# A change to a kernel

A Trainium2 kernel in Tile. Each change is traced through the code before it is run; then its result is given, and at the end why.

## The inputs

From the reference program:

~~~python
D_MODEL = 1024
BATCH = 1
SEQ = 256
DEPTH = 1
GRID_W = 64
CTX_LEN = 256
MLA_HEADS = 8
MLA_Q_RANK = 256
MLA_KV_RANK = 256
MLA_NOPE = 64
MLA_ROPE = 32
MLA_V = 64
MLA_SCALE = (MLA_NOPE + MLA_ROPE) ** -0.5
Q_BLOCK = 128
RET_HEADS = 4
RET_DK = 128
RET_DV = 128
RET_CHUNK = 128
D_FF = 2816
CONV_WIDTH = 3
ROPE_BASE = 10000.0
EPS = 1e-6
MLA_WIDTH = MLA_HEADS * MLA_V
RET_WIDTH = RET_HEADS * RET_DV
MIX_WIDTH = MLA_WIDTH + RET_WIDTH
IN_SIZES = (MLA_Q_RANK, MLA_KV_RANK, MLA_ROPE, RET_HEADS * RET_DK, RET_HEADS * RET_DK, RET_WIDTH, RET_WIDTH)
IN_SPLITS = tuple(int(v) for v in np.cumsum(IN_SIZES)[:-1])
IN_COLS = int(sum(IN_SIZES))
DEPTH_2 = 2
N_A_LAYERS = DEPTH_2 // 2
N_B_LAYERS = DEPTH_2 - N_A_LAYERS
CHUNK = 128
GMLP_WIDTH = 2 * D_MODEL
GMLP_GROUPS = 16
GMLP_GROUP_DIM = GMLP_WIDTH // GMLP_GROUPS
N_HEADS = 16
HEAD_DIM = D_MODEL // N_HEADS
FFN_HIDDEN = -(-8 * D_MODEL // (3 * 256)) * 256
_drawn_inputs = setup_inputs
def setup_inputs(seed=0):
    out = dict(first_inputs(seed))
    for name, value in second_inputs(seed + 1).items():
        if name != "x":
            out[name + "_2"] = value
    return out
def setup_inputs(seed=0):
    import zlib
    import numpy as np
    out = dict(_drawn_inputs(seed))
    spreads = {}
    factors = {'g_norm1': 8.0,
     'g_q': 8.0,
     'w_uq': 2.672,
     'g_kv': 8.0,
     'g_ret': 8.0,
     'g_norm2': 8.0,
     'conv_b': 8.0,
     'g_final': 2.728,
     'ada_b_2': 2.688,
     'pre_mix_g_2': 3.007,
     'post_ffn_g_2': 2.966,
     'a_b_in_2': 64.0,
     'a_ln_g_2': 56.347,
     'a_ln_b_2': 64.0,
     'kv_ada_b_2': 8.0,
     'kv_norm_g_2': 4.241,
     'k_norm_g_2': 8.0,
     'b_q_norm_g_2': 7.738,
     'post_mix_g_2': 5.688,
     'a_b_s_2': 7.993}
    for name, (base, spread) in spreads.items():
        noise = np.random.default_rng([zlib.crc32(name.encode()), seed]).standard_normal(out[name].shape)
        drawn = base * np.exp(spread * noise) if base else spread * noise
        out[name] = __import__('jax').numpy.asarray(drawn.astype(out[name].dtype))
    for name, factor in factors.items():
        out[name] = (out[name] * factor).astype(out[name].dtype)
    return out
~~~

## The kernel

This version passes the check below. Parts that the changes do not touch are left out, as marked.

~~~python
from collections import deque
from contextlib import ExitStack
import numpy as np
import concourse.bass as bass
import concourse.tile as tile
from concourse import mybir
F32 = mybir.dt.float32
F32R = mybir.dt.float32r
BF16 = mybir.dt.bfloat16
AF = mybir.ActivationFunctionType
ALU = mybir.AluOpType
AX = mybir.AxisListType
P = 128
D = 1024
KD = 8
T = 256
EPS = 1e-6
DFF = 2816
KF = 22
MLA_SCALE = 96.0 ** -0.5
NEG = -1.0e30
U4 = 1056
WMAX = 1040
R_RAW = 5
R_W = 7
L_W = 5
TAIL = 4
HEAD = 3
SPLIT_W = 4
SPLIT_J = 4
CUT = 2
V_SHARE = 0.93
V_LAG = 0.5
V_BACK = 3000
V_FORE = 6000
V_STEP = 600
A_LAG = 2
N_U4 = 18
N_U2 = 6
N_A = 3
ORDER = (
    "gt1", "B_f1", "A_f1", "B_m0", "A_m0", "B_f02", "gt2", "A_f02", "g_m0", "B_kv", "A_kv", "B_m1", "A_m1", "g_f0",
    "B_f12", "A_f12", "g_m1", "g_f1",
)
PACE = dict(
    rq=3, b=7, rk=12, rv=14, rg=15, uq=15, ukv=16, wo=29, fa0=30, fg0=35, fa1=38, fg1=41, fa2=43, fg2=45, dn=64, v0=64,
    v1=65, u0=67, u1=71, ao=80, sg00=86, su00=92, sg01=98, su01=105, sg02=109, su02=113, dn0=126, vf=127, k=131, q=135,
    g=139, fo=140, sg10=141, su10=142, sg11=143, su11=144, sg12=144, su12=144, dn1=144,
)
_COLS = [
    ("c", 1024), ("c_ctx", 1024), ("c_2", 1024), ("g_norm1", 1024), ("b_ada", 6144),
    ("g_norm2", 1024), ("pre_mix_g_2", 2048), ("pre_ffn_g_2", 2048), ("ada_b_2", 12288),
    ("kv_norm_g_2", 1024), ("kv_ada_b_2", 2048), ("g_q", 256), ("g_kv", 256),
    ("conv_w", 3 * 2 * DFF), ("conv_b", 2 * DFF), ("a_b_in_2", 4096), ("a_ln_g_2", 2048),
    ("a_ln_b_2", 2048),
]
_COFF = {}
_n = 0
for _name, _len in _COLS:
    _COFF[_name] = _n
    _n += _len // P
NPACK = _n
def _consts():
    p = np.arange(P)
# ... lines 65 to 71 stand in the diff
        return pos.astype(np.float32)[:, None] * inv.astype(np.float32)[None, :]
    def tables(ang):
        c, s = np.cos(ang.astype(np.float64)), np.sin(ang.astype(np.float64))
        return (np.concatenate([c, c], -1).astype(np.float32), np.concatenate([-s, s], -1).astype(np.float32))
    cr, sr = tables(angles(t // 64, 16))
    cc, sc = tables(angles(t % 64, 16))
    cos_ax = np.concatenate([cr, cc], -1)
    sin_ax = np.concatenate([sr, sc], -1)
    cos_rt, sin_rt = tables(angles(t, 128))
    def tt(a):
        return a.reshape(2, P, -1).transpose(1, 0, 2).reshape(P, -1)
    expo = np.stack([t + 1.0, 256.0 - t, 255.0 - t, t * 1.0], -1).astype(np.float32)
    cb = np.concatenate([tt(cos_ax), tt(sin_ax), tt(cos_rt), tt(sin_rt), tt(expo)], axis=1)
    diff = (t[None, :] - t[:, None]).astype(np.float32)
    e1 = tt(np.maximum(diff, 0.0))
    e2 = tt(np.maximum(-diff, 0.0))
    cc_ = np.concatenate([e1, e2], axis=1)
    return ca, np.ascontiguousarray(cb), np.ascontiguousarray(cc_)
class Ledger:
    def __init__(self, engine, load):
        self.engine, self.load = engine, load
    def __getattr__(self, name):
        f = getattr(self.engine, name)
        def op(out, *args, **kw):
            src = args[0] if name in ("reduce_sum", "reduce_max", "bn_stats") else out
            n = 1
            for d in src.shape[1:]:
                n *= d
            self.load["vector"] += 60 + 1.05 * n * (0.6 if name in ("tensor_scalar", "tensor_copy") else 1)
            return f(out, *args, **kw)
        return op
class Core:
    def __init__(self, nc, load):
        self.nc, self.vector = nc, Ledger(nc.vector, load)
    def __getattr__(self, name):
        return getattr(self.nc, name)
class FT:
    def __init__(self, b, nk, name):
        n = (nk + 3) // 4
        self.b, self.nk, self.name = b, nk, name
        self.hu = Units(b, name + "h", n)
        self.lu = Units(b, name + "l", n)
    def hi(self, k):
        return self.hu[k // 4][:, k % 4]
    def lo(self, k):
        return self.lu[k // 4][:, k % 4]
class Units:
    def __init__(self, b, name, n):
        self.b, self.name, self.u = b, name, [None] * n
    def __getitem__(self, j):
        if self.u[j] is None:
            self.u[j] = self.b.u4([P, 4, T], F32R, f"{self.name}{j}")
        return self.u[j]
class Modulate:
    def __init__(self, b, ps, q, tt, A, B, ft):
        self.b, self.ps, self.q, self.A, self.B, self.ft = b, ps, q, A, B, ft
        self.sl = slice(tt * P, (tt + 1) * P)
        self.h = b.u2([P, 4, P], F32, "h32")
    def values(self, js, eng):
        nc = self.b.nc
        for j in js:
            k = 4 * self.q + j
            src, A, B = self.ps[:, j * P : (j + 1) * P], self.A[:, k : k + 1], self.B[:, k : k + 1]
            if eng is nc.scalar:
                nc.scalar.activation(self.h[:, j], src, AF.Identity, bias=B, scale=A)
            else:
                nc.vector.tensor_scalar(self.h[:, j], src, A, B, op0=ALU.mult, op1=ALU.add)
    def his(self, j0, j1):
        self.b.nc.scalar.copy(self.ft.hu[self.q][:, j0:j1, self.sl], self.h[:, j0:j1])
    def los(self, j0, j1):
        hi = self.ft.hu[self.q].bitcast(F32)[:, j0:j1, self.sl]
        self.b.nc.vector.tensor_tensor(self.ft.lu[self.q][:, j0:j1, self.sl], self.h[:, j0:j1], hi, op=ALU.subtract)
    def parts(self, j0, j1):
        self.his(j0, j1)
        self.los(j0, j1)
class Gated:
    gate = None
    direct = True
    def __init__(self, b, tt, ps):
        self.b, self.nc, self.ps = b, b.nc, ps
        self.x = b.x[:, tt]
        self.g = b.need(self.gate)
        self.ss = b.st(2, "ss")
# ... lines 155 to 161 left out
    def scale(self):
# ... lines 163 to 176 left out
class Normed(Gated):
    direct = False
    def early(self, b):
        if b == 0:
            self.ys = self.b.st(2, "yss")
        self.b.sumsq(self.ys[:, b : b + 1], self.ps[b], 1.0 / 32.0)
        super().early(b)
    def scale(self):
# ... lines 185 to 188 left out
class Final(Gated):
    def early(self, b):
        super().early(b)
        if b == 0:
            self.t2 = self.b.u4([P, D], F32, "xg")
            self.s2 = self.b.st(2, "ss2")
# ... lines 195 to 199 left out
    def scale(self):
# ... lines 201 to 205 left out
    def norm(self):
        nc, b = self.nc, self.b
        e, q = b.st(1, "fe"), b.st(1, "fq")
# ... lines 209 to 216 left out
class Builder:
    def __init__(self, tc, ins, out, ctx):
# ... lines 219 to 224 left out
        self.cp = pool("const", 1)
# ... lines 226 to 244 left out
        self.after = None
# ... lines 246 to 251 left out
    def st(self, n, name):
        self.uid += 1
        return self.ps_.tile([P, n], F32, tag="st", name=f"{name}_{self.uid}")
# ... lines 255 to 257 left out
    def const(self, shape, dt, name):
        return self.cp.tile(shape, dt, tag=name, name=name)
# ... lines 260 to 266 left out
    def tr(self, out, in_, n=P):
        self.load["tensor"] += 107
        self.nc.tensor.transpose(out, in_, self.ident[:n, :n])
    def rsqrt(self, ss, n, name):
        nc = self.nc
        e = self.st(n, name + "e")
        nc.gpsimd.tensor_scalar(e, ss, EPS, None, op0=ALU.add)
        r = self.st(n, name + "r")
        nc.gpsimd.tensor_tensor(r, e, self.mhalf[:, :n], op=ALU.pow)
        return r
    def sumsq(self, acc, src, scale):
        n = src.free_size() if callable(src.free_size) else src.free_size
        self.nc.scalar.activation(self.junk[:, :n], src, AF.Square, scale=scale, accum_out=acc)
# ... lines 280 to 353 left out
        after, self.after = self.after, None
# ... lines 355 to 396 left out
    def gemm_b(self, ft, nk, nm, name, pre=None, spread=None):
        ps = [self.bank(f"{name}{j}") for j in range((nm + 1) // 2)]
        k = 0
        while k < nk:
# ... lines 401 to 404 left out
            for j, (wh, wl) in enumerate(ws):
                kk = k + j
                for m in range(nm):
# ... lines 408 to 427 left out
        def add(name, w, c0, s, kind, b=None, gain=None, brow=None):
# ... lines 429 to 491 left out
        nc = self.nc
        gi, k, raw, _ = self.araws.popleft()
        name, w, c0, s, kind, b, gain, brow = self.groups[gi]
        sv = self.sil[:, k, s : s + 1]
        if k == 0:
            waiting = [j for j in self.jobs if j[1] is not None]
            if len(waiting) == 2:
                self.jobs.remove(waiting[0])
                waiting[0][2]()
            self.acc = self.pacc.tile([P, D], F32, tag="acc", name=f"acc_{name}")
            nc.vector.tensor_scalar(self.acc, raw, sv, None, op0=ALU.mult)
        else:
            nc.vector.scalar_tensor_tensor(self.acc, raw, sv, self.acc, op0=ALU.mult, op1=ALU.add)
        if k == 7:
            acc = self.acc
            if kind == "gate":
                self.gates[name], row = self.gates[name]
                nc.vector.tensor_tensor(acc[0:1, :], acc[0:1, :], row, op=ALU.add)
            self.jobs.append([7, name, lambda: self.finish_ada(gi, acc)])
        self.n_calc = 8 * gi + k + 1
    def run_jobs(self, free=True, force=None):
        for j in list(self.jobs):
            j[0] -= 1
            if (j[0] <= 0 and (free or j[1] is None)) or force is not None and force == j[1]:
                self.jobs.remove(j)
                j[2]()
    def fill(self, n):
        for j in [j for j in self.jobs if j[1] is not None][:n]:
            self.jobs.remove(j)
            j[2]()
    def finish_ada(self, gi, acc):
        nc = self.nc
        name, w, c0, s, kind, b, gain, brow = self.groups[gi]
        if kind == "gate":
            gt = self.gates[name]
            for h in range(2):
                ps = self.bank("gps")
                self.mm(ps, self.ones, acc[:, h * 512 : (h + 1) * 512], True, True)
                o = gt[:, h * 512 : (h + 1) * 512]
                if gain is None:
                    nc.scalar.copy(o, ps)
                else:
                    nc.vector.tensor_tensor(o, ps, o, op=ALU.mult)
            return
        col = self.st(8, "col")
        for q in range(2):
            ps = self.x_transpose(acc, q)
            for m in range(4):
                nc.scalar.activation(self.junk[:, :P], ps[:, m * P : (m + 1) * P], AF.Copy,
                                     accum_out=col[:, 4 * q + m : 4 * q + m + 1])
        v = self.const([P, 8], F32, f"v_{name}")
        nc.vector.tensor_tensor(v, col, self.pk[:, b : b + 8], op=ALU.add)
        if kind == "sc":
            nc.vector.scalar_tensor_tensor(v, v, 1.0, self.pk[:, gain : gain + 8], op0=ALU.add, op1=ALU.mult)
        self.vec[name] = v
    def need(self, name):
        gi = [g[0] for g in self.groups].index(name)
        while self.n_calc < 8 * (gi + 1):
            if not self.araws:
                self.pump_load()
            self.pump_calc()
        self.run_jobs(force=name)
        return self.vec.get(name) if name in self.vec else self.gates[name]
    def x_transpose(self, xs, q):
        ps = self.bank("xt")
        for j in range(4):
            k = 4 * q + j
            self.tr(ps[:, j * P : (j + 1) * P], xs[:, k * P : (k + 1) * P])
        return ps
    def split(self, ft, k, n, src):
        self.split_hi(ft, k, n, src)
        self.split_lo(ft, k, n, src)
    def split_hi(self, ft, k, n, src):
        u, o = k // 4, k % 4
        self.nc.scalar.copy(ft.hu[u][:, o : o + n], src)
    def split_lo(self, ft, k, n, src):
        u, o = k // 4, k % 4
        self.nc.vector.tensor_tensor(ft.lu[u][:, o : o + n], src, ft.hu[u].bitcast(F32)[:, o : o + n], op=ALU.subtract)
    def start(self):
        nc, i = self.nc, self.i
# ... lines 572 to 579 stand in the diff
        nc.gpsimd.memset(self.mhalf, -0.5)
        self.junk = self.const([P, D], BF16, "junk")
        self.sil = self.const([P, 8, 3], F32, "sil")
        nc.scalar.activation(self.sil, pk[:, 0:24].rearrange("p (s k) -> p k s", s=3), AF.Silu)
        ps = [self.bank(f"ada{b}") for b in range(3)]
        acc = [self.u4([P, 768], F32, "acc0") for _ in range(2)]
        rows = self.u4([2, D], F32, "arow0"), self.u4([2, 512], F32, "arow1")
        un = [[None, None], [None, None]]
        xs = {}
        def stats(a, src):
            ss = self.st(1, "ss")
            self.sumsq(ss, src, 1.0 / 32.0)
            r = self.rsqrt(ss, 1, "rs")
            xs[a] = self.u4([P, D], F32, "xs")
            nc.scalar.activation(xs[a], src, AF.Copy, scale=r)
        def trans(a):
            for q in range(2):
                if a % 2 == 0:
                    un[a // 2][q] = self.u4([P, 4, T], F32, "xsT")
                p_ = self.x_transpose(xs[a], q)
                t0 = (a % 2) * P
                nc.scalar.copy(un[a // 2][q][:, :, t0 : t0 + P], p_.rearrange("p (k t) -> p k t", k=4))
        for k in range(8):
            raw = [self.raw() for _ in range(2)]
            for z in range(2):
                nc.sync.dma_start(raw[z][:, :D], i["w_ada"][k * P : (k + 1) * P, z * D : (z + 1) * D])
            if k == 1:
                for t in range(2):
                    nc.sync.dma_start(self.x[:, t], i["x"][t * P : (t + 1) * P, :])
                nc.sync.dma_start(ca, i["ca"])
                nc.sync.dma_start(pk[:, 24:], i["pack"][:, 24:])
            for s in range(2):
                if k == 0:
                    nc.vector.tensor_scalar(acc[s], raw[1][:, 256:1024], self.sil[:, k, s : s + 1], None, op0=ALU.mult)
                else:
                    nc.vector.scalar_tensor_tensor(acc[s], raw[1][:, 256:1024], self.sil[:, k, s : s + 1], acc[s],
                                                   op0=ALU.mult, op1=ALU.add)
            for b in range(3):
                n = 256 if b == 2 else 512
                self.mm(ps[b][0:2, :n], self.sil[:, k, 0:2], raw[b // 2][:, (b % 2) * 512 : (b % 2) * 512 + n], k == 0, k == 7)
                if k == 7:
                    o = rows[b // 2][:, (b % 2) * 512 : (b % 2) * 512 + n]
                    (nc.vector.tensor_copy if b == 1 else nc.scalar.copy)(o, ps[b][0:2, :n])
            if k in (2, 3):
                stats(k - 2, self.x[:, k - 2])
            if k in (3, 4):
                trans(k - 3)
        pt = self.bank("adaT")
        for s in range(2):
            for m in range(6):
                c = 2 * (10 + m) + s
                self.mm(pt[:, c : c + 1], acc[s][:, m * P : (m + 1) * P], self.ones[:, 0:1], True, True)
        for m in range(10):
            self.tr(pt[:, 2 * m : 2 * m + 2], rows[m // 8][:, (m % 8) * P : (m % 8 + 1) * P], 2)
        self.ahead(1)
        v = self.const([P, 2, 2, 8], F32, "v_start")
        b0, g0 = _COFF["b_ada"], _COFF["g_norm1"]
        nc.vector.tensor_tensor(
            v, pt[:, :32].rearrange("p (v k s) -> p s v k", v=2, s=2),
            pk[:, b0 : b0 + 16].rearrange("p (v k) -> p v k", v=2).unsqueeze(1).to_broadcast([P, 2, 2, 8]),
            op=ALU.add)
        nc.vector.scalar_tensor_tensor(
            v[:, :, 1], v[:, :, 1], 1.0, pk[:, g0 : g0 + 8].unsqueeze(1).to_broadcast([P, 2, 8]),
            op0=ALU.add, op1=ALU.mult)
        fts = [FT(self, 8, "hx"), FT(self, 8, "hc")]
        def pair(s, k):
            u_ = un[s][k // 4]
            for j in range(k % 4, k % 4 + 2):
                kk = k - k % 4 + j
                nc.vector.tensor_scalar(u_[:, j], u_[:, j], v[:, s, 1, kk : kk + 1], v[:, s, 0, kk : kk + 1],
                                        op0=ALU.mult, op1=ALU.add)
            self.split(fts[s], k, 2, u_[:, k % 4 : k % 4 + 2])
        def context():
            ctx = [self.u4([P, D], F32, f"ctx{t}") for t in range(2)]
            for t in range(2):
                nc.sync.dma_start(ctx[t], i["ctx"][t * P : (t + 1) * P, :])
            return [lambda t=t: stats(2 + t, ctx[t]) for t in range(2)] + [lambda t=t: trans(2 + t) for t in range(2)]
        return fts, pair, context
    def rope(self, dst, src, cos, sin, nh, w, name):
        nc = self.nc
# ... lines 660 to 663 left out
        c_b = cos.unsqueeze(1).to_broadcast([P, nh, n]) if nh > 1 else cos.unsqueeze(1)
# ... lines 665 to 669 left out
        for z in range(2):
            s_ = sn[:, :, z].unsqueeze(1)
            if nh > 1:
                s_ = s_.to_broadcast([P, nh, g, w])
            nc.vector.tensor_tensor(b5[:, :, :, z], s5[:, :, :, 1 - z], s_, op=ALU.mult)
        nc.vector.tensor_tensor(dst, a, t2.rearrange("p (h n) -> p h n", h=nh), op=ALU.add)
    def mixer1(self, hx, hc, pair, context):
# ... lines 677 to 680 left out
        heads = lambda p_: p_.rearrange("p (h n) -> p h n", h=4)
        flat = lambda p_: p_.rearrange("p h n -> p (h n)")
# ... lines 683 to 695 left out
        cax = self.const([P, 144], F32, "cax")
# ... lines 697 to 703 left out
        lg = self.const([P, 8], F32, "lg")
# ... lines 705 to 718 left out
        ss = self.st(6, "lss")
# ... lines 720 to 722 left out
        kpe = self.const([P, 4, 32], F32, "kpe")
# ... lines 724 to 730 left out
        def low_scale():
            rl = box["rl"]
            for a in range(4):
                pe = lok[a // 2][:, a % 2, 256:288].unsqueeze(1)
# ... lines 735 to 774 left out
        dec = self.const([P, 2, 4, 4], F32, "dec")
        self.lns = self.const([P, 1], F32, "lns")
# ... lines 777 to 789 left out
        def decays():
            nc.gpsimd.memset(self.lns, float(np.log(P ** -0.5)))
            nc.scalar.activation(lg, lg, AF.Exp)
# ... lines 793 to 796 left out
            nc.scalar.activation(dec, dec, AF.Exp)
# ... lines 798 to 801 left out
        def decay_masks(z):
# ... lines 803 to 806 left out
            nc.scalar.activation(dm[z], dm[z], AF.Exp, bias=self.lns)
# ... lines 808 to 852 left out
        def gn_1(t):
            mv = self.st(8, "rmv")
            for h in range(4):
                b6 = self.st(6, "rbn")
# ... lines 857 to 908 left out
        for a in range(4):
            nc.gpsimd.tensor_copy(k96[a][:, :, 64:96], kpe[:, a : a + 1].to_broadcast([P, 8, 32]))
# ... lines 911 to 939 left out
        def stage_s(u):
            h, t = divmod(u, 2)
            SB[u] = s_ = self.bank("sc")
            self.mm(s_, kq[h][:, 512 + t * P : 512 + (t + 1) * P], kq[h][:, :512], True, True)
        def stage_m(u):
            mx = MX[u] = self.st(1, "mx")
            nc.vector.reduce_max(mx, SB[u], axis=AX.X)
            nc.vector.tensor_scalar(mx, mx, -MLA_SCALE, None, op0=ALU.mult)
        def stage_e(u):
            p_ = SP[u] = self.u2([P, 512], F32, "P")
            sm = SM[u] = self.st(1, "sm")
            nc.scalar.activation(p_, SB.pop(u), AF.Exp, bias=MX.pop(u), scale=MLA_SCALE, accum_out=sm)
        def stage_n(u):
            p_, sm = SP[u], SM.pop(u)
            nc.vector.reciprocal(sm, sm)
            nc.vector.tensor_scalar(p_, p_, sm, None, op0=ALU.mult)
        def stage_p(u):
# ... lines 957 to 960 left out
            p_ = SP.pop(u)
            for a in range(4):
                self.tr(pp[:, a * P : (a + 1) * P], p_[:, a * P : (a + 1) * P])
# ... lines 964 to 1008 left out
    def rsqrt2(self, ss, name):
        nc = self.nc
        e = self.st(1, name + "e")
        nc.gpsimd.tensor_scalar(e, ss[:, 0:1], EPS, None, op0=ALU.add)
        nc.gpsimd.tensor_tensor(e, e, ss[:, 1:2], op=ALU.add)
        r = self.st(1, name + "r")
        nc.gpsimd.tensor_tensor(r, e, self.mhalf[:, 0:1], op=ALU.pow)
        return r
    def residual(self, ft, nk, name, upd, mods, pre=None, spread=None, split=False):
# ... lines 1018 to 1028 left out
        if mods is None:
            for tt in range(2):
                u[tt].early(0)
                u[tt].early(1)
                u[tt].scale()
# ... lines 1034 to 1041 left out
        u[0].scale()
# ... lines 1043 to 1050 left out
        nc.scalar.activation(xs[0][:, 512:], src[:, 512:], AF.Copy, scale=r)
        u[1].early(1)
        u[1].scale()
# ... lines 1054 to 1068 left out
        else:
# ... lines 1070 to 1088 left out
            nc.scalar.activation(xs[1][:, 512:], src[:, 512:], AF.Copy, scale=r)
# ... lines 1090 to 1158 left out
    def conv_ffn(self, h):
# ... lines 1160 to 1163 left out
        def conv_mid(dst, ps, f):
            for m in range(2):
                c = cw + nt + f + m
                nc.scalar.activation(dst[:, m], ps[:, m * T : (m + 1) * T], AF.Identity,
                                     bias=pk[:, cbias + f + m : cbias + f + m + 1], scale=pk[:, c : c + 1])
# ... lines 1169 to 1174 left out
        for c0, w in self.ffn_widths():
            nm = w // P
            f0 = c0 // P
            av = [self.u4([P, 4, T], F32, "fav") for _ in range((nm + 3) // 4)]
# ... lines 1179 to 1185 left out
            else:
                pa = self.gemm_b(h, 8, nm, "fa", spread=7)
                self.skew(nm // 2, lambda j, pair=pair, pa=pa, f0=f0: conv_mid(pair(j), pa[j], f0 + 2 * j),
                          lambda j, pair=pair, pa=pa, f0=f0: conv_sides(pair(j), pa[j], f0 + 2 * j))
            pg = self.gemm_b(h, 8, nm, "fg", spread=7)
# ... lines 1191 to 1204 left out
            self.skew(nm // 2, f1, f2, f3, f4, f5, f6)
        return hid
    def swiglu(self, h):
        nc = self.nc
        hid = FT(self, KF, "hid")
        for c0, w in self.ffn_widths():
            nm = w // P
            f0 = c0 // P
            gv = [self.u4([P, 4, T], F32, "sgv") for _ in range((nm + 3) // 4)]
# ... lines 1214 to 1218 left out
            else:
                pg = self.gemm_b(h, 8, nm, "sg", spread=7)
                for j in range(nm // 2):
                    self.bg.append(lambda j=j, f=fg, pg=pg: f(j, pg[j]))
            pu = self.gemm_b(h, 8, nm, "su", spread=7)
# ... lines 1224 to 1230 left out
            self.skew(nm // 2, fu, fh, fl)
        return hid
    def gmlp_prep(self):
# ... lines 1234 to 1241 left out
        def mask(j, q):
            sl = slice(4 * q, 4 * q + 4)
            nc.gpsimd.tensor_tensor(ws[j][:, sl], ws[j][:, sl], self.m01.unsqueeze(1).to_broadcast([P, 4, P]), op=ALU.mult)
# ... lines 1245 to 1256 left out
    def gmlp(self, h):
# ... lines 1258 to 1266 left out
        bn = [self.st(24, f"vbn{t}") for t in range(2)]
# ... lines 1268 to 1287 left out
        def ln_1(t):
            mv = self.st(2, "vmv")
            nc.vector.bn_aggr(mv, bn[t].rearrange("p (q s) -> p q s", s=6))
            mvr[t] = mv, self.rsqrt(mv[:, 1:2], 1, "vrs")
        def ln_2(t):
            mv, r = mvr[t]
            for j in range(2):
                nc.vector.tensor_scalar(v[t][j], v[t][j], mv[:, 0:1], r, op0=ALU.subtract, op1=ALU.mult)
        lg, bo = _COFF["a_ln_g_2"], _COFF["a_b_in_2"]
        gd = [self.u4([P, 4, T], F32, "gd") for _ in range(4)]
        def gate(g):
            dst = gd[g // 4][:, g % 4 : g % 4 + 2]
            ps = self.bank("sg")
            for z in range(2):
                for t in range(2):
                    self.mm(ps[:, z * T + t * P : z * T + (t + 1) * P],
                            v[t][(g + z) // 8][:, ((g + z) % 8) * P : ((g + z) % 8 + 1) * P],
                            self.wsT[(g + z) // 8][:, (g + z) % 8], True, True)
            for z in range(2):
                nc.vector.scalar_tensor_tensor(
                    dst[:, z].rearrange("p (n t) -> p n t", n=2),
                    ps[:, z * T : (z + 1) * T].rearrange("p (n t) -> p n t", n=2),
                    pk[:, lg + g + z : lg + g + z + 1],
                    self.t2[(g + z) // 8][:, (g + z) % 8].unsqueeze(1).to_broadcast([P, 2, P]),
                    op0=ALU.mult, op1=ALU.add)
        y = FT(self, 16, "y")
        def u_evac(j, ps):
            us = {}
            def pair(m):
                g = 8 * j + 2 * m
                return g, gd[g // 4][:, g % 4 : g % 4 + 2]
            def u1(m):
                g, _ = pair(m)
                us[m] = self.u2([P, 2, T], F32, "u")
                for z in range(2):
                    nc.scalar.activation(us[m][:, z], ps[m][:, z * T : (z + 1) * T], AF.Gelu_apprx_tanh,
                                         bias=pk[:, bo + g + z : bo + g + z + 1])
            def u2(m):
                g, a = pair(m)
                nc.vector.tensor_tensor(a, a, us.pop(m), op=ALU.mult)
            def u3(m):
                g, a = pair(m)
                self.split_hi(y, g, 2, a)
            def u4(m):
                g, a = pair(m)
                self.split_lo(y, g, 2, a)
            self.skew(4, u1, u2, u3, u4)
        for f in (ln_1, ln_2):
            for t in range(2):
                bg(lambda f=f, t=t: f(t))
        for g in range(0, 16, 2):
            bg(lambda g=g: self.defer(3, lambda: gate(g)))
        ps = self.gemm_b(h, 8, 8, "u0")
        u_evac(0, ps)
        ps = self.gemm_b(h, 8, 8, "u1")
        u_evac(1, ps)
        return y
    def fox(self, hkv, hq):
        nc, i = self.nc, self.i
        gk = self.const([P, 2, 64], F32, "gkq")
        nc.sync.dma_start(gk[:, 0], i["k_norm_g_2"].partition_broadcast(P).rearrange("q o n -> q (o n)"))
        nc.sync.dma_start(gk[:, 1], i["b_q_norm_g_2"].partition_broadcast(P).rearrange("q o n -> q (o n)"))
        fb = self.const([P, 16], F32, "fb")
        nc.sync.dma_start(fb, i["kv_b_f_2"].partition_broadcast(P).rearrange("q o n -> q (o n)"))
        bg = self.bg.append
        hr = {}
        def hn_1(ps, key):
            ss = self.st(16, "hss")
            for b in range(2):
                sq = self.u2([P, 8, 64], F32, "hsq")
                nc.scalar.activation(sq.rearrange("p h n -> p (h n)"), ps[b], AF.Square, scale=0.125)
                nc.vector.reduce_sum(ss[:, 8 * b : 8 * b + 8], sq, axis=AX.X)
            hr[key] = self.rsqrt(ss, 16, "hrs")
        def hn_2(ps, key, dst, gain):
            r = hr[key]
            for b in range(2):
                o = dst[:, 8 * b : 8 * b + 8, :64]
                nc.vector.tensor_tensor(o, ps[b].rearrange("p (h n) -> p h n", h=8),
                                        r[:, 8 * b : 8 * b + 8].unsqueeze(2).to_broadcast([P, 8, 64]), op=ALU.mult)
                if gain:
                    nc.vector.tensor_tensor(o, o, gk[:, 0].unsqueeze(1).to_broadcast([P, 8, 64]), op=ALU.mult)
        both = lambda f: [(f, 0, (0, 1)), (f, 1, (0, 1))]
        three = lambda f: [(f, 0, (0, 1, 2)), (f, 1, (0, 1, 2))]
        psv = self.gemm_a(three(hkv), 8, [(0, 384), (384, 384), (768, 272)], "vf", head=HEAD, tail=3, spread=6)
# ... lines 1372 to 1378 stand in the diff
            nc.scalar.copy(vf[:, 384:768], psv[t][1][:, :384])
# ... lines 1380 to 1386 stand in the diff
            nc.vector.tensor_scalar(w, z, 1.0, None, op0=ALU.add)
            nc.vector.tensor_scalar(d, w, -1.0, None, op0=ALU.add)
            nc.vector.tensor_tensor(d, z, d, op=ALU.subtract)
            nc.vector.reciprocal(r, w)
            nc.vector.tensor_tensor(d, d, r, op=ALU.mult)
            nc.scalar.activation(w, w, AF.Ln)
            nc.vector.tensor_tensor(w, w, d, op=ALU.add)
            nc.vector.tensor_scalar(lf, lf, 0.0, None, op0=ALU.min)
            nc.vector.tensor_tensor(lf, lf, w, op=ALU.subtract)
        def cumsum():
            pd = self.bank("dc")
            self.mm(pd[:, 0:16], self.m01, lf[:, 0:16], True, True)
            self.mm(pd[:, 16:32], self.m01, lf[:, 16:32], True, False)
            self.mm(pd[:, 16:32], self.ones, lf[:, 0:16], False, True)
            for t in range(2):
                dt_ = pd[:, 16 * t : 16 * t + 16].unsqueeze(2)
                nc.vector.tensor_copy(qa[t][:, :, 64:65], dt_)
                nc.vector.tensor_scalar(ka[t][:, :, 65:66], dt_, -1.0, None, op0=ALU.mult)
                nc.gpsimd.memset(qa[t][:, :, 65:66], 1.0)
                nc.gpsimd.memset(ka[t][:, :, 64:65], 1.0)
        def gains():
            nc.vector.tensor_scalar(gk[:, 0], gk[:, 0], 0.125, None, op0=ALU.mult)
            nc.vector.tensor_tensor(gk[:, 0], gk[:, 0], gk[:, 1], op=ALU.mult)
        bg(lambda: (logsig(), gains(), self.defer(5, cumsum)))
        psk = self.gemm_a(both(hkv), 8, [(0, 512), (512, 512)], "k")
        for t in range(2):
            bg(lambda t=t: hn_1(psk[t], ("k", t)))
        for t in range(2):
            bg(lambda t=t: hn_2(psk[t], ("k", t), ka[t], True))
        psq = self.gemm_a(both(hq), 8, [(0, 512), (512, 512)], "q")
        for t in range(2):
            bg(lambda t=t: hn_1(psq[t], ("q", t)))
        for t in range(2):
            bg(lambda t=t: hn_2(psq[t], ("q", t), qa[t], False))
        gf = [self.u4([P, 4, T], F32, f"gf{j}") for j in range(2)]
        oF = FT(self, 8, "of")
        kq, SP, SM, PT, pv, SB, MX, PB = ({} for _ in range(8))
        def stage_t(h):
            b = self.bank("fT")
            for t in range(2):
                self.tr(b[:66, t * P : (t + 1) * P], ka[t][:, h])
                self.tr(b[:66, T + t * P : T + (t + 1) * P], qa[t][:, h])
            t_ = self.u2([66, 512], F32, "fkq")
            (nc.vector.tensor_copy if h % 4 == 0 else nc.scalar.copy)(t_, b[:66, :])
            kq[h] = t_
        def stage_s(h):
            t_ = kq.pop(h)
            s_ = SB[h] = self.bank("fs")
            self.mm(s_[:, 0:P], t_[:, T : T + P], t_[:, 0:P], True, True)
# ... lines 1436 to 1453 stand in the diff
            nc.vector.tensor_scalar(p_[:, 0:P], p_[:, 0:P], sm[:, 0:1], None, op0=ALU.mult)
            nc.vector.tensor_scalar(p_[:, P : 3 * P], p_[:, P : 3 * P], sm[:, 1:2], None, op0=ALU.mult)
        def stage_p(h):
            p_ = SP.pop(h)
            b = PB[h] = self.bank("fPT")
            for j in range(3):
                self.tr(b[:, j * P : (j + 1) * P], p_[:, j * P : (j + 1) * P])
        def stage_q(h):
            t_ = PT[h] = self.u4([P, 384], F32, "fPTs")
            nc.scalar.copy(t_, PB.pop(h)[:, :384])
        def stage_v(h):
            if h % 4 == 0:
                pv[h // 4] = self.bank("fpv")
            b = pv[h // 4]
            pr = (h % 4) // 2
            rows = slice((h % 2) * 64, (h % 2) * 64 + 64)
            t_ = PT.pop(h)
            self.mm(b[rows, pr * T : (pr + 1) * T], vv[0][:, h], t_[:, 0:T], True, False)
            self.mm(b[rows, pr * T + P : (pr + 1) * T], vv[1][:, h], t_[:, T:384], False, True)
        def stage_w(q):
            g = gf[q // 2][:, 2 * (q % 2) : 2 * (q % 2) + 2]
            nc.vector.tensor_tensor(g, g, pv[q].rearrange("p (m t) -> p m t", m=2), op=ALU.mult)
            self.split(oF, 2 * q, 2, g)
        psg = self.gemm_b(hq, 8, 8, "g")
        self.flush_bg()
        stage_t(0)
        for j in range(4):
            nc.scalar.activation(gf[j // 2][:, 2 * (j % 2) : 2 * (j % 2) + 2], psg[j].rearrange("p (m t) -> p m t", m=2), AF.Sigmoid)
        for h in range(1, 4):
            stage_t(h)
        for h in range(3):
            stage_s(h)
            stage_m(h)
            stage_e(h)
        stage_t(4)
        stage_n(0)
        stage_n(1)
        for h in range(16):
            stage_p(h)
            if h + 3 < 16:
                stage_s(h + 3)
            if h >= 5 and h % 4 == 1:
                stage_w(h // 4 - 1)
            if h + 3 < 16:
                stage_m(h + 3)
            stage_q(h)
            if h + 3 < 16:
                stage_e(h + 3)
            if h + 2 < 16:
                stage_n(h + 2)
            if h >= 1:
                stage_v(h - 1)
            if h + 5 < 16:
                stage_t(h + 5)
        stage_v(15)
        stage_w(3)
        return oF
    def build(self):
        nc, i = self.nc, self.i
        w = i["w_in"]
        plan = self.plan
        for name, c0, wd in (("rq", 544, 512), ("b", 0, 544), ("rk", 1056, 512), ("rv", 1568, 512), ("rg", 2080, 512)):
            plan(name, w, 0, 8, c0, wd)
        plan("uq", i["w_uq"], 0, 2, 0, 768)
        plan("ukv", i["w_ukv"], 0, 2, 0, 1024)
        plan("wo", i["w_out"], 0, 8, 0, 1024)
        for j, (c0, wd) in enumerate(self.ffn_widths()):
            plan(f"fa{j}", i["w_up"], 0, 8, c0, wd)
            plan(f"fg{j}", i["w_up"], 0, 8, DFF + c0, wd)
        plan("dn", i["w_down"], 0, 22, 0, 1024)
        for name, c0 in (("v0", 2048), ("v1", 3072), ("u0", 0), ("u1", 1024)):
            plan(name, i["a_w_in_2"], 0, 8, c0, 1024)
        plan("ao", i["a_w_out_2"], 0, 16, 0, 1024)
        def plan_ffn(l):
            gu = i["ffn_w_gu_2"][l]
            for j, (c0, wd) in enumerate(self.ffn_widths()):
                plan(f"sg{l}{j}", gu, 0, 8, c0, wd)
                plan(f"su{l}{j}", gu, 0, 8, DFF + c0, wd)
            plan(f"dn{l}", i["ffn_w_down_2"][l], 0, 22, 0, 1024)
        plan_ffn(0)
# ... lines 1534 to 1573 left out
def _arrays(inputs):
    f = lambda n: np.ascontiguousarray(inputs[n])
# ... lines 1576 to 1579 left out
    for name, n in (("c", 0), ("c_ctx", 0), ("c_2", 0)) + tuple(_COLS[3:]):
        cols.append(np.asarray(inputs[name]).reshape(-1, P).T)
    out["pack"] = np.ascontiguousarray(np.concatenate(cols, axis=1))
# ... lines 1583 to 1593 left out
    out["a_wsT_2"] = np.ascontiguousarray(np.asarray(inputs["a_w_s_2"])[0].transpose(2, 0, 1)).reshape(P, 2048)
# ... lines 1595 to 1597 left out
    out["ca"], out["cb"], out["cc"] = _consts()
    return {n: np.ascontiguousarray(a) for n, a in out.items()}
# ... lines 1600 to 1614 left out
~~~

## The check

Each version is built for the chip and then run in the instruction-level simulator with its race detector on. The run must end, and the outputs must be finite and agree with the reference within bounds. A version can fail by a data race, a semaphore race, a deadlock, NaN or inf, wrong values, a read of memory that it has not written, or a refusal by the build. The simulator fills memory that was never written with NaN and refuses most reads of bytes that still belong to an earlier tile. Tile gives a tile its slot at its first write; tiles of one tag take their slots in the order in which the code first writes them, while other ready work may be reordered; a deadlock over slots is found when the kernel is built.

## Change 1, to the kernel above

~~~diff
--- before.py
+++ after.py
@@ -65,7 +65,7 @@
     ident = np.eye(P, dtype=np.float32)
     m01 = (p[:, None] <= p[None, :]).astype(np.float32)
     nm = np.where(p[None, :] <= p[:, None], 0.0, NEG).astype(np.float32)
-    ca = np.concatenate([ident, m01, nm], axis=1)
+    ca = np.concatenate([ident, m01, 0.0 * nm, nm], axis=1).astype(np.float32)
     t = np.arange(T)
     def angles(pos, dim):
         inv = np.float32(10000.0) ** (-np.arange(0, dim, 2, dtype=np.float32) / np.float32(dim))
@@ -572,8 +572,8 @@
         self.pk = pk = self.const([P, NPACK], F32, "pk")
         nc.sync.dma_start(pk[:, 0:24], i["pack"][:, 0:24])
         self.x = self.const([P, 2, D], F32, "x")
-        ca = self.const([P, 384], F32, "ca")
-        self.ident, self.m01, self.nm = ca[:, 0:P], ca[:, P : 2 * P], ca[:, 2 * P : 3 * P]
+        ca = self.const([P, 512], F32, "ca")
+        self.ident, self.m01, self.nmz = ca[:, 0:P], ca[:, P : 2 * P], ca[:, 2 * P :]
         self.ones = self.const([P, P], F32, "ones")
         nc.gpsimd.memset(self.ones, 1.0)
         self.mhalf = self.const([P, 32], F32, "mhalf")
@@ -1372,7 +1372,8 @@
         vv = [self.u4([P, 16, 64], F32, f"vv{t}") for t in range(2)]
         ka = [self.u4([P, 16, 66], F32, f"ka{t}") for t in range(2)]
         qa = [self.u4([P, 16, 66], F32, f"qa{t}") for t in range(2)]
-        lf = self.st(32, "lf")
+        lfs = self.const([P, 5, 32], F32, "lf")
+        lf = lfs[:, 0]
         for t in range(2):
             vf = vv[t].rearrange("p h n -> p (h n)")
             nc.scalar.copy(vf[:, 0:384], psv[t][0][:, :384])
@@ -1380,7 +1381,7 @@
             nc.vector.tensor_tensor(lf[:, 16 * t : 16 * t + 16], psv[t][2][:, 256:272], fb, op=ALU.add)
             nc.vector.tensor_copy(vf[:, 768:1024], psv[t][2][:, :256])
         def logsig():
-            z, w, d, r = (self.st(32, n) for n in ("lz", "lw", "ld", "lr"))
+            z, w, d, r = (lfs[:, n] for n in range(1, 5))
             nc.vector.tensor_scalar(z, lf, -1.0, None, op0=ALU.mult)
             nc.vector.tensor_tensor(z, z, lf, op=ALU.min)
             nc.scalar.activation(z, z, AF.Exp)
@@ -1436,18 +1437,15 @@
             self.mm(s_[:, P : 3 * P], t_[:, T + P : 2 * T], t_[:, 0:T], True, True)
         def stage_m(h):
             s_ = SB[h]
-            dg = s_.rearrange("p (a n) -> p a n", a=2)[:, :, :P]
-            nc.vector.tensor_tensor(dg, dg, self.nm.unsqueeze(1).to_broadcast([P, 2, P]), op=ALU.add)
             mx = MX[h] = self.st(2, "fmx")
-            nc.vector.reduce_max(mx[:, 0:1], s_[:, 0:P], axis=AX.X)
-            nc.vector.reduce_max(mx[:, 1:2], s_[:, P : 3 * P], axis=AX.X)
-            nc.vector.tensor_scalar(mx, mx, -1.0, None, op0=ALU.mult)
+            for t, o in ((0, s_[:, 0:P]), (1, s_[:, P : 3 * P])):
+                nc.vector.tensor_tensor_reduce(o, o, self.nmz[:, (1 - t) * P :], -1.0, -NEG, ALU.add, ALU.min, mx[:, t : t + 1])
         def stage_e(h):
             s_, mx = SB.pop(h), MX.pop(h)
             p_ = SP[h] = self.u4([P, 384], F32, "fP")
             sm = SM[h] = self.st(2, "fsm")
-            nc.scalar.activation(p_[:, 0:P], s_[:, 0:P], AF.Exp, bias=mx[:, 0:1], accum_out=sm[:, 0:1])
-            nc.scalar.activation(p_[:, P : 3 * P], s_[:, P : 3 * P], AF.Exp, bias=mx[:, 1:2], accum_out=sm[:, 1:2])
+            nc.scalar.activation(p_[:, 0:P], s_[:, 0:P], AF.Exp, bias=mx[:, 0:1], scale=-1.0, accum_out=sm[:, 0:1])
+            nc.scalar.activation(p_[:, P : 3 * P], s_[:, P : 3 * P], AF.Exp, bias=mx[:, 1:2], scale=-1.0, accum_out=sm[:, 1:2])
         def stage_n(h):
             p_, sm = SP[h], SM.pop(h)
             nc.vector.reciprocal(sm, sm)
~~~

### Trace

**Step 1. The hunks in order.**
- `_consts`: `ca` becomes `[ident, m01, 0.0 * nm, nm]`, 4 x 128 = 512 columns, cast to float32.
- `start`: the SBUF constant `ca` grows from 384 to 512 columns. `self.nm` goes, and `self.nmz = ca[:, 2 * P :]` (256 columns) arrives.
- `fox`: `lf` leaves the `st` tag for plane 0 of a constant `[P, 5, 32]` with tag `lf`.
- `logsig`: `z, w, d, r` become planes 1 to 4 of that tile.
- `stage_m`: a mask add, two `reduce_max` and a negation become two `tensor_tensor_reduce`, in place on PSUM bank `fs`, with results in the two columns of `mx`.
- `stage_e`: both exponentials gain `scale=-1.0`.

**Step 2. Who writes `nmz` before its first read?** `nc.sync.dma_start(ca, i["ca"])` at `k == 1` fills the whole tile. The source is `out["ca"], out["cb"], out["cc"] = _consts()`, so the array now has 512 columns, the same as the tile. `ident` and `m01` keep columns 0:128 and 128:256, so the transposes, `mask` and `cumsum` are unaffected. Columns 256:384 hold `0.0 * nm`: NEG is a finite -1e30, so each product is 0.0 or -0.0 and never NaN. Columns 384:512 hold `nm`. The declaration of the DRAM input is left out; the printed lines show only the array's shape.

**Step 3. Is `self.nm` still read by anything?** In the printed code its only reader was the removed `dg` line in `stage_m`. `mask` and `cumsum` use `m01`. A reader in left-out lines cannot be seen and is not assumed.

**Step 4. Do the mask columns fall on the right scores?** `stage_s` writes `s_[:, 0:P]` for the first query block against keys 0:128, and `s_[:, P : 3 * P]` for the second block against keys 0:256. The old view with a=2 has rows of 256 columns and takes the first 128 of each, that is 0:128 and 256:384.
- t=0: `nmz[:, (1 - 0) * P :]` is columns 128:256 of `nmz`, that is `nm`, 128 wide, against `s_[:, 0:128]`.
- t=1: `nmz[:, 0:]` is 256 wide, against `s_[:, 128:384]`. Zeros meet bank columns 128:256 and `nm` meets 256:384.

The masked columns are the same as before, and both widths match.

**Step 5. What does the fused instruction compute?** The arguments after the tensors are -1.0, 1e30, `ALU.add`, `ALU.min` and the accumulator. Read as scale, initial value, elementwise operation, reduction and destination, the output is -(s + mask) and the accumulator is min(1e30, every output) = -max(s + mask). The Trainium skill does not state this call's argument order, so that reading rests on the operands: -1.0 as a scale and +1e30 as the seed of a minimum are the only consistent roles. Take row 0 of t=0: column 0 is open and gives -s00, while columns 1 to 127 give about 1e30. The minimum is -s00. Row 127 has all 128 columns open. For t=1 row 0, 129 columns are open. No row is fully masked, so the seed never wins.

**Step 6. Does `stage_e` undo the sign?** ScalarE forms func(scale * in + bias), so each element is exp(-1.0 * (-(s + mask)) + mx) = exp(s + mask - max). The open maximum gives exp(0) = 1. A masked element gives exp(-1e30 - max), which is 0. The sums are at least 1, so the `reciprocal` in `stage_n` is finite. The old negation of `mx` has gone and the minimum over negated values replaces it: the sign is applied exactly once.

**Step 7. Are the operands legal?** One tensor input, `o`, is in PSUM and the other, `nmz`, is in SBUF. The Trainium skill's PSUM page says that a VectorE instruction may take at most one tensor input from PSUM and must write 4-byte dtypes there; both hold, since the scores are fp32. The output has the same start, step and length as the PSUM input, so it is an exact in-place overlay. The 2-port modes need SBUF operands, so the split-half hazard for shifted overlaps does not arise. The accumulator is a `[P, 1]` fp32 slice in SBUF. All operands start at partition 0, so no differing-quadrant hazard exists. The `Ledger` wrapper takes `out` for its count: `src = out`, of 128 and 256 columns, and passes the remaining positionals on.

**Step 8. Is the order across engines held?** TensorE writes `fs`, VectorE reads and rewrites it, and ScalarE reads it and `mx`. All go through Tile tiles: the bank, and `mx` from `st`. The vector-engine page warns that an accumulator output read by the next instruction without a wait is stale; here the reader `bias=mx[:, 0:1]` touches a tile recorded as an output, so Tile emits the wait. It also serializes two engines on one bank. The two reductions write different columns of `mx`, and each is written before its own read. For h=0, 8 and 15 the sequence is the same: `stage_s`, `stage_m`, `stage_e`, with `SB.pop(h)` last. No wait was hand-written, so none is orphaned.

**Step 9. Is every plane of `lfs` written before it is read?** Plane 0: t=0 writes columns 0:16 and t=1 writes 16:32 by the `fb` add, before `logsig` is queued. In `logsig`, `z` is written from `lf`, `w` from `z`, `d` from `w`, then `r` by `reciprocal(r, w)` before `d * r`. No plane is read first. `lf` ends as min(lf, 0) - w, and `cumsum`, deferred after it, reads columns 0:16 and 16:32. Indexing `lfs[:, n]` gives `[P, 32]`, the old shape.

**Step 10. Can the move upset slots or space?** Five tiles leave the `st` rotation, including one that stayed live until `cumsum`. That shortens holds there and adds none. Tag `lf` is allocated once, in a pool of one slot, and no other printed constant has that name. `ca` grows by 512 B and `lfs` takes 640 B per partition, 1152 B in all. The `st` slot may shrink, since 32 columns was the widest printed size and 24 is the next. The total depends on left-out pool sizes, so no sum can be formed.

**Step 11. Weighing.** No fault was found on the printed lines. The riskiest new access is the in-place `tensor_tensor_reduce` on bank `fs` with its accumulator into `mx`; `bias=mx[:, 0:1], scale=-1.0` closes its sign, and `self.nmz[:, (1 - t) * P :]` its alignment. The residual doubts are the unseen argument order, first a matter of wrong values, and about 1 KiB of SBUF, first a build refusal. The forecast is that the version passes.

Verdict before the run: it passes the check (chance of passing: 77 in 100).

### Result

The version passed the check.

## Why change 1 passed

A near version produced NaN or inf:

~~~text
NonfiniteError: dt.float32@fs_997_9066_set:[[512, 128], [1, 128]]_acted has 5510 nonfinite elements, 33.63037109375%
~~~

From that version to this one (the hunks that bear on the fault; 4 others are left out):

~~~diff
--- before.py
+++ after.py
@@ -1437,15 +1438,13 @@
         def stage_m(h):
             s_ = SB[h]
-            dg = s_.rearrange("p (a n) -> p a n", a=2)[:, :, :P]
-            nc.vector.tensor_tensor(dg, dg, self.nm.unsqueeze(1).to_broadcast([P, 2, P]), op=ALU.add)
             mx = MX[h] = self.st(2, "fmx")
-            nc.vector.tensor_tensor_reduce(s_[:, 0:P], s_[:, 0:P], self.nm, 1.0, NEG, ALU.add, ALU.max, mx[:, 0:1])
-            nc.vector.reduce_max(mx[:, 1:2], s_[:, P : 3 * P], axis=AX.X, negate=True)
+            for t, o in ((0, s_[:, 0:P]), (1, s_[:, P : 3 * P])):
+                nc.vector.tensor_tensor_reduce(o, o, self.nmz[:, (1 - t) * P :], -1.0, -NEG, ALU.add, ALU.min, mx[:, t : t + 1])
         def stage_e(h):
             s_, mx = SB.pop(h), MX.pop(h)
             p_ = SP[h] = self.u4([P, 384], F32, "fP")
             sm = SM[h] = self.st(2, "fsm")
-            nc.scalar.activation(p_[:, 0:P], s_[:, 0:P], AF.Exp, bias=mx[:, 0:1], accum_out=sm[:, 0:1])
-            nc.scalar.activation(p_[:, P : 3 * P], s_[:, P : 3 * P], AF.Exp, bias=mx[:, 1:2], accum_out=sm[:, 1:2])
+            nc.scalar.activation(p_[:, 0:P], s_[:, 0:P], AF.Exp, bias=mx[:, 0:1], scale=-1.0, accum_out=sm[:, 0:1])
+            nc.scalar.activation(p_[:, P : 3 * P], s_[:, P : 3 * P], AF.Exp, bias=mx[:, 1:2], scale=-1.0, accum_out=sm[:, 1:2])
         def stage_n(h):
             p_, sm = SP[h], SM.pop(h)
~~~

The scores get a mask, a row maximum and a sign inside one instruction, so the easy break is the sign of `mx`. Here each output is -(s + mask), and `ALU.min` from the seed `-NEG` leaves -max in `mx`. `scale=-1.0` in `stage_e` then gives exp(s + mask - max), at most 1 per element.

The near version shows the break. For the first block it used `1.0, NEG, ALU.add, ALU.max, mx[:, 0:1]`, with no negation. For the second block it had `negate=True`. Hence `bias=mx[:, 0:1]` made exp(s + max), which overflows fp32 wherever s + max exceeds about 88. The message fits: `[[512, 128], [1, 128]]` on `fs` is 128 partitions by 128 columns, the shape of the first block, and 5510 of 16384 is 33.63%. The count stays under the 8256 unmasked entries of that triangle. The mask was also added twice there, about -2e30, still finite and so not the cause.

The deciding rule comes from the code together with the ScalarE page's func(scale * in + bias): the bias must carry -max. The reading of the reduce arguments is inferred from operands and supported by the pass.

The trace in hindsight. The forecast was right, and steps 5 and 6 decided it: they follow the sign through the minimum and through `scale=-1.0`, the thing the near version got wrong. Recounted: 512 + 640 = 1152 B, 129 open columns in row 0 of t=1, and mask columns 0:128 and 256:384 of the bank all hold. Step 5 rested on a guess about argument order, which the trace said; the pass supports it. The pass also settles the DRAM declaration and the SBUF room left open in steps 2 and 10, as well as unseen readers of `self.nm` in step 3, as far as the build goes. The behaviour on a chip is not run.

To carry over. When a softmax's mask, maximum and negation are fused into one reduce, follow the sign of the accumulator into the exponential's bias and scale, separately for each block, and require exp(s - max).
